# A change to a kernel

A Trainium2 kernel in Tile. Each change is traced through the code before it is run; then its result is given, and at the end why.

## The reference

~~~python
import jax, jax.numpy as jnp
from jax import lax
import numpy as np
D_MODEL = 1024
BATCH = 1
SEQ = 2048
DEPTH = 1
A_HEADS = 8
A_HEAD_DIM = 64
A_WIDTH = A_HEADS * A_HEAD_DIM
DILATED_PATTERNS = ((128, 1), (512, 4), (2048, 16))
BLOCK = 128
B_HEADS = 8
B_NOPE_DIM = 64
B_ROPE_DIM = 32
B_V_DIM = 64
B_WIDTH = B_HEADS * B_V_DIM
Q_LORA_RANK = 256
KV_LORA_RANK = 128
ROPE_THETA = 10000.0
MIX_WIDTH = A_WIDTH + B_WIDTH
IN_SPLITS = (A_WIDTH, A_WIDTH, A_WIDTH, A_WIDTH, Q_LORA_RANK, KV_LORA_RANK, B_ROPE_DIM, B_WIDTH)
IN_WIDTH = A_WIDTH * 4 + Q_LORA_RANK + KV_LORA_RANK + B_ROPE_DIM + B_WIDTH
LN_EPS = 1e-5
RMS_EPS = 1e-6
DEEPNORM_ALPHA = (2 * DEPTH) ** 0.25
DEEPNORM_BETA = (8 * DEPTH) ** -0.25
kernel_name = "hybrid_dilated_mla_deepnorm"
def _split(h, sizes):
    out, start = [], 0
    for sz in sizes:
        out.append(h[..., start:start + sz])
        start += sz
    return out
def _rmsnorm(t, g):
    t32 = t.astype(jnp.float32)
    t32 = t32 * lax.rsqrt(jnp.mean(t32 * t32, axis=-1, keepdims=True) + RMS_EPS)
    return (t32 * g.astype(jnp.float32)).astype(t.dtype)
def _layernorm(t, g, b):
    t32 = t.astype(jnp.float32)
    mu = jnp.mean(t32, axis=-1, keepdims=True)
    var = jnp.mean(jnp.square(t32 - mu), axis=-1, keepdims=True)
    y = (t32 - mu) * lax.rsqrt(var + LN_EPS)
    return y * g.astype(jnp.float32) + b.astype(jnp.float32)
def _alibi_slopes(n_heads):
    return 2.0 ** (-8.0 * jnp.arange(1, n_heads + 1, dtype=jnp.float32) / n_heads)
def _rope_tables(seq_len, dim):
    inv_freq = ROPE_THETA ** (-jnp.arange(0, dim, 2, dtype=jnp.float32) / dim)
    ang = jnp.arange(seq_len, dtype=jnp.float32)[:, None] * inv_freq[None, :]
    ang = jnp.concatenate([ang, ang], axis=-1)
    return jnp.cos(ang), jnp.sin(ang)
def _apply_rope(t, cos, sin):
    half = t.shape[-1] // 2
    rot = jnp.concatenate([-t[..., half:], t[..., :half]], axis=-1)
    return t * cos + rot * sin
def _dilated_pattern(q, k, v, slopes, window, dilation):
    bsz, S, H, Dh = q.shape
    W = window // dilation
    n = S // dilation
    nb = -(-n // BLOCK)
    n_pad = nb * BLOCK
    n_prev = -(-W // BLOCK)
    span = (n_prev + 1) * BLOCK
    def residues(t):
        return t.reshape(bsz, n, dilation, H, Dh).transpose(0, 2, 1, 3, 4)
    qs = jnp.pad(residues(q), ((0, 0), (0, 0), (0, n_pad - n), (0, 0), (0, 0)))
    qs = qs.reshape(bsz, dilation, nb, BLOCK, H, Dh)
    def key_band(t):
        t = jnp.pad(residues(t), ((0, 0), (0, 0), (n_prev * BLOCK, n_pad - n), (0, 0), (0, 0)))
        t = t.reshape(bsz, dilation, nb + n_prev, BLOCK, H, Dh)
        return jnp.concatenate([t[:, :, i:i + nb] for i in range(n_prev + 1)], axis=3)
    kw, vw = key_band(k), key_band(v)
    qi = jnp.arange(BLOCK)[:, None]
    kj = jnp.arange(span)[None, :]
    rel = qi + n_prev * BLOCK - kj
    kpos = jnp.arange(nb)[:, None, None] * BLOCK - n_prev * BLOCK + kj[None]
    valid = (rel >= 0)[None] & (rel <= W)[None] & (kpos >= 0)
    bias = -slopes[:, None, None] * (rel * dilation).astype(jnp.float32)[None]
    s = jnp.einsum('brnqhd,brnkhd->brnhqk', qs, kw) * (Dh ** -0.5) + bias
    s = jnp.where(valid[:, None], s, -jnp.inf)
    m = jnp.max(s, axis=-1)
    p = jnp.exp(s - m[..., None])
    l = jnp.sum(p, axis=-1)
    acc = jnp.einsum('brnhqk,brnkhd->brnqhd', p, vw)
    def back(t):
        t = t.reshape((bsz, dilation, n_pad) + t.shape[4:])[:, :, :n]
        t = jnp.moveaxis(t, 1, 2)
        return t.reshape((bsz, S) + t.shape[3:])
    return back(acc), back(m.transpose(0, 1, 2, 4, 3)), back(l.transpose(0, 1, 2, 4, 3))
def _dilated_mixture(q, k, v):
    slopes = _alibi_slopes(q.shape[2])
    parts = [_dilated_pattern(q, k, v, slopes, w, d) for (w, d) in DILATED_PATTERNS]
    m_all = jnp.max(jnp.stack([pm for (_, pm, _) in parts], axis=0), axis=0)
    num = 0.0
    den = 0.0
    for acc, pm, pl in parts:
        wgt = jnp.exp(pm - m_all)
        num = num + acc * wgt[..., None]
        den = den + pl * wgt
    return num / den[..., None]
def _mla_attention(q_nope, q_rope, k_nope, k_rope, v):
    bsz, S, H, _ = q_nope.shape
    nb = S // BLOCK
    scale = (B_NOPE_DIM + B_ROPE_DIM) ** -0.5
    qn = jnp.moveaxis(q_nope.reshape(bsz, nb, BLOCK, H, -1), 1, 0)
    qr = jnp.moveaxis(q_rope.reshape(bsz, nb, BLOCK, H, -1), 1, 0)
    kpos = jnp.arange(S)
    def block(args):
        qn_b, qr_b, b = args
        s = (jnp.einsum('bqhd,bkhd->bhqk', qn_b, k_nope)
             + jnp.einsum('bqhd,bkd->bhqk', qr_b, k_rope)) * scale
        qpos = b * BLOCK + jnp.arange(BLOCK)
        s = jnp.where((kpos[None, :] <= qpos[:, None])[None, None], s, -jnp.inf)
        p = jax.nn.softmax(s, axis=-1)
        return jnp.einsum('bhqk,bkhd->bqhd', p, v)
    o = lax.map(block, (qn, qr, jnp.arange(nb)))
    return jnp.moveaxis(o, 0, 1).reshape(bsz, S, H, -1)
def setup_inputs(seed: int = 0) -> dict:
    key = jax.random.key(seed)
    ks = jax.random.split(key, 9)
    f32 = jnp.float32
    x = jax.random.normal(ks[0], (BATCH, SEQ, D_MODEL), f32)
    w_in = jax.random.normal(ks[1], (D_MODEL, IN_WIDTH), f32) * D_MODEL ** -0.5
    q_norm_g = 1.0 + 0.02 * jax.random.normal(ks[2], (Q_LORA_RANK,), f32)
    w_uq = jax.random.normal(ks[3], (Q_LORA_RANK, B_HEADS * (B_NOPE_DIM + B_ROPE_DIM)), f32) * Q_LORA_RANK ** -0.5
    kv_norm_g = 1.0 + 0.02 * jax.random.normal(ks[4], (KV_LORA_RANK,), f32)
    w_ukv = jax.random.normal(ks[5], (KV_LORA_RANK, B_HEADS * (B_NOPE_DIM + B_V_DIM)), f32) * KV_LORA_RANK ** -0.5
    w_o = jax.random.normal(ks[6], (MIX_WIDTH, D_MODEL), f32) * (MIX_WIDTH ** -0.5) * DEEPNORM_BETA
    ln_g = 1.0 + 0.02 * jax.random.normal(ks[7], (D_MODEL,), f32)
    ln_b = 0.02 * jax.random.normal(ks[8], (D_MODEL,), f32)
    return {"x": x, "w_in": w_in, "q_norm_g": q_norm_g, "w_uq": w_uq, "kv_norm_g": kv_norm_g,
            "w_ukv": w_ukv, "w_o": w_o, "ln_g": ln_g, "ln_b": ln_b}
def reference(x, w_in, q_norm_g, w_uq, kv_norm_g, w_ukv, w_o, ln_g, ln_b):
    bsz, S, _ = x.shape
    f32 = jnp.float32
    cos, sin = _rope_tables(S, B_ROPE_DIM)
    for _ in range(DEPTH):
        h = x @ w_in
        a_q, a_k, a_v, a_gate, c_q, c_kv, k_rope, b_gate = _split(h, IN_SPLITS)
        shp = (bsz, S, A_HEADS, A_HEAD_DIM)
        a_out = _dilated_mixture(a_q.reshape(shp).astype(f32), a_k.reshape(shp).astype(f32),
                                 a_v.reshape(shp).astype(f32))
        a_out = a_out.reshape(bsz, S, A_WIDTH).astype(x.dtype) * jax.nn.silu(a_gate)
        q = (_rmsnorm(c_q, q_norm_g) @ w_uq).reshape(bsz, S, B_HEADS, B_NOPE_DIM + B_ROPE_DIM)
        kv = (_rmsnorm(c_kv, kv_norm_g) @ w_ukv).reshape(bsz, S, B_HEADS, B_NOPE_DIM + B_V_DIM)
        q_nope = q[..., :B_NOPE_DIM].astype(f32)
        q_rope = _apply_rope(q[..., B_NOPE_DIM:].astype(f32), cos[:, None, :], sin[:, None, :])
        k_nope = kv[..., :B_NOPE_DIM].astype(f32)
        v = kv[..., B_NOPE_DIM:].astype(f32)
        k_r = _apply_rope(k_rope.astype(f32), cos, sin)
        b_out = _mla_attention(q_nope, q_rope, k_nope, k_r, v)
        b_out = b_out.reshape(bsz, S, B_WIDTH).astype(x.dtype) * jax.nn.silu(b_gate)
        y = jnp.concatenate([a_out, b_out], axis=-1) @ w_o
        x = _layernorm(DEEPNORM_ALPHA * x.astype(f32) + y.astype(f32), ln_g, ln_b).astype(x.dtype)
    return x
_drawn_inputs = setup_inputs
def setup_inputs(seed=0):
    import zlib
    import numpy as np
    out = dict(_drawn_inputs(seed))
    spreads = {}
    factors = {'q_norm_g': 8.0, 'w_uq': 2.702, 'kv_norm_g': 8.0, 'ln_g': 2.862, 'ln_b': 2.991}
    for name, (base, spread) in spreads.items():
        noise = np.random.default_rng([zlib.crc32(name.encode()), seed]).standard_normal(out[name].shape)
        drawn = base * np.exp(spread * noise) if base else spread * noise
        out[name] = __import__('jax').numpy.asarray(drawn.astype(out[name].dtype))
    for name, factor in factors.items():
        out[name] = (out[name] * factor).astype(out[name].dtype)
    return out
~~~

## The kernel

This version passes the check below. Parts that the changes do not touch are left out, as marked.

~~~python
from collections import deque
from contextlib import ExitStack
import numpy as np
import concourse.bass as bass
import concourse.tile as tile
from concourse import mybir
F32 = mybir.dt.float32
F32R = mybir.dt.float32r
BF16 = mybir.dt.bfloat16
AF = mybir.ActivationFunctionType
ALU = mybir.AluOpType
AX = mybir.AxisListType
# ... lines 13 to 15 left out
S = 2048
D = 1024
KT = D // P
NC = 4
CH = S // NC
NB = S // P
HEADS = 8
PAIRS = HEADS // 2
NEG = -1.0e30
# ... lines 25 to 32 left out
TA = 0.22
TB = 0.28
TC = 0.22
TD = 0.25
K1T = (4, 6, 8)
WOT = (16, 18.5, 21, 26.5, 25.5, 28)
# ... lines 39 to 44 stand in the diff
KT3 = (1, 2, 13, 14, 15, 16)
T2 = 0.4
G2 = 1
AD = lambda kb, h: kb % 3 == 1
PV = 0
EPD = 1
EPL = 0
WP = 0
WL = 2
OB = 2
LEAD4 = 98
ALPHA = 2.0 ** 0.25
SCALE_B = 96.0 ** -0.5
INV_FREQ = [
    "0x1.0000000000000p+0", "0x1.1feb340000000p-1", "0x1.43d1360000000p-2", "0x1.6c310e0000000p-3",
    "0x1.99999a0000000p-4", "0x1.ccab860000000p-5", "0x1.030dc40000000p-5", "0x1.235a720000000p-6",
    "0x1.47ae140000000p-7", "0x1.7089380000000p-8", "0x1.9e7c6e0000000p-9", "0x1.d22a500000000p-10",
    "0x1.0624de0000000p-10", "0x1.26d42c0000000p-11", "0x1.4b96be0000000p-12", "0x1.74eea60000000p-13",
# ... lines 63 to 68 stand in the diff
    out, in_ = (f32(t) if t.dtype == F32R else t for t in (out, in_))
    eng.dma_start(out=out, in_=in_)
def strip(ap):
    return ap.rearrange("p (r i) -> p i r", r=16)
def flat(ap):
    return ap
# ... lines 75 to 89 left out
class Order:
# ... lines 91 to 96 left out
    def _pin(self, ins):
        if self.prev is not None:
            self.tc.add_manual_dep(
                ins.ins, self.prev.name,
                mybir.DependencyInfo(mybir.DependencyClass.NoSync, mybir.DependencyReason.DATA), reason="order")
        self.prev = ins.ins
    def matmul(self, out, lhsT, rhs, start, stop):
        self._pin(self.tc.nc.tensor.matmul(out, lhsT, rhs, start=start, stop=stop))
# ... lines 105 to 119 left out
class InOrder:
    def __init__(self, tc, engine):
        self.tc, self.engine, self.prev = tc, engine, None
    def __getattr__(self, name):
        def call(*args, **kwargs):
            ins = getattr(self.engine, name)(*args, **kwargs)
            if self.prev is not None:
                self.tc.add_manual_dep(
                    ins.ins, self.prev.name,
                    mybir.DependencyInfo(mybir.DependencyClass.NoSync, mybir.DependencyReason.DATA), reason="order")
# ... lines 130 to 132 left out
def body(ctx, tc, a, out):
    nc = tc.nc
    pe, act = Order(tc), InOrder(tc, nc.scalar)
    dram = ctx.enter_context(tc.tile_pool(name="dram", bufs=1, space=DRAM))
    def scratch(name, shape):
        return dram.tile(shape, F32, name=name)
    aqn, aqh, aql = (scratch(n, [512, S]) for n in ("aqn", "aqh", "aql"))
    akh, akl = scratch("akh", [512, S]), scratch("akl", [512, S])
    cnh, cnl = scratch("cnh", [384, S]), scratch("cnl", [384, S])
    ali = scratch("ali", [HEADS, 5, S])
    av = scratch("av", [S, 512])
    gat = scratch("gat", [D, S])
    qnh, qnl = scratch("qnh", [512, S]), scratch("qnl", [512, S])
    qrh, qrl = scratch("qrh", [256, S]), scratch("qrl", [256, S])
    knh, knl = scratch("knh", [512, S]), scratch("knl", [512, S])
    ssq, rms = scratch("ssq", [2, S]), scratch("rms", [2, S])
    krh, krl = scratch("krh", [32, S]), scratch("krl", [32, S])
    bv = scratch("bv", [S, 512])
    mixd = scratch("mixd", [D, S])
    mdr = scratch("mdr", [PAIRS, 3, 2, S])
    nmd = scratch("nmd", [PAIRS, 2, S])
    sums = scratch("sums", [2 * PAIRS * NC, 2, CH])
    const = ctx.enter_context(tc.tile_pool(name="const", bufs=1))
    ident = const.tile([P, P], F32, name="ident")
    dma(nc.scalar, out=ident, in_=a["ident"])
    identb = const.tile([P, P], BF16, name="identb")
    nc.vector.tensor_copy(identb, ident)
    ones = const.tile([P, 64], F32, name="ones")
    nc.vector.memset(ones, 1.0)
    msk = const.tile([P, 3, 512], BF16, name="msk")
    mxb = const.tile([P, 512], BF16, name="mxb")
    bigp = ctx.enter_context(tc.tile_pool(name="bigp", bufs=1))
    def big(shape, dt, name):
        return bigp.tile(shape, dt, tag="big", name=name, bufs=16)
    def three(o, lh, ll, rh, rl, n):
# ... lines 168 to 178 left out
    def load_pair(p, sync=nc.sync, room=None):
        d = {}
        cols = slice(p * P, (p + 1) * P)
        def rows(h):
            return slice((2 * p + h) * 64, (2 * p + h) * 64 + 64)
        def kx(h):
            t = d["KX", h] = big([P, S], F32R, "KX")
            dma(sync, out=t[0:64, :], in_=akh[rows(h), :])
            dma(sync, out=t[64:128, :], in_=akl[rows(h), :])
        def qx(h):
            t = d["QX", h] = big([P, S], F32R, "QX")
            dma(sync, out=t[0:64, :], in_=aql[rows(h), :])
            dma(sync, out=t[64:128, :], in_=aqh[rows(h), :])
        def ky(h):
            t = d["KY", h] = big([67, S], F32R, "KY")
            dma(sync, out=t[0:64, :], in_=akh[rows(h), :])
            dma(sync, out=t[64:67, :], in_=ali[2 * p + h, 0:3, :])
        def qy(h):
            t = d["QY", h] = big([67, S], F32R, "QY")
            dma(sync, out=t[0:64, :], in_=aqh[rows(h), :])
            dma(sync, out=t[64:66, :], in_=ali[2 * p + h, 3:5, :])
            dma(sync, out=t[66:67, :], in_=nmd[p, h : h + 1, :])
        def vb():
            t = d["vb"] = room() if room else big([P, NB, P], F32, "vb")
            for c in range(4):
                dma(sync, out=t[:, 4 * c : 4 * c + 4, :],
                    in_=av.rearrange("(c j v) d -> c j v d", c=4, v=4)[c, :, :, cols])
        def vc():
            t = d["vc"] = big([P, NB, P], F32, "vc")
            dma(sync, out=t, in_=av.rearrange("(j r) d -> j r d", r=16)[:, :, cols])
# ... lines 209 to 212 left out
    with ExitStack() as p1:
        wp = p1.enter_context(tc.tile_pool(name="wp", bufs=2))
        ps = p1.enter_context(tc.tile_pool(name="ps", bufs=1, space=PSUM))
        xraw = [big([P, 4, CH], F32, f"xr{g}") for g in range(2)]
        wraw = [big([P, 2, KT, P], F32, f"wr{g}") for g in range(2)]
        xt = []
        def room_x(c):
            xt.append([[big([P, 4, CH], F32R, f"x{w}{c}{g}") for g in range(2)] for w in "hl"])
# ... lines 221 to 228 left out
        def load_w(j, pool=None, tags=("wh", "wl"), parts=1):
# ... lines 230 to 233 left out
            for i in range(parts):
                ks = slice(i * n, (i + 1) * n)
                t = wp.tile([P, KT, P], F32, tag="ws", name="ws")
                dma(nc.sync, out=t[:, ks], in_=a["wi"][j][:, ks])
                nc.scalar.copy(h[:, ks], t[:, ks])
                nc.gpsimd.tensor_sub(l[:, ks], t[:, ks], f32(h[:, ks]))
            return h, l
        def m_tile(w, c):
            o = mm()
            run(three(o, lambda k: w[0][:, k, :], lambda k: w[1][:, k, :],
                      lambda k: xh(c, k), lambda k: xl(c, k), KT))
            return o
        def spill(st, o, hi_d, lo_d, rows, cols, scale=1.0):
            h = st.tile([P, CH], F32R, tag="hi", name="hi")
# ... lines 248 to 250 left out
            dma(nc.sync, out=hi_d[rows, cols], in_=h)
            dma(nc.sync, out=lo_d[rows, cols], in_=l)
        def spill_times(st, o, r, hi_d, lo_d, rows, cols):
            t = st.tile([P, CH], F32, tag="sc", name="sc", bufs=SCB)
            nc.vector.tensor_mul(t, o, r)
            spill(st, t, hi_d, lo_d, rows, cols)
        def spill_q(st, o, rows, cols):
            h = st.tile([P, CH], F32R, tag="hi", name="hi")
# ... lines 259 to 263 left out
            dma(nc.sync, out=aqn[rows, cols], in_=h)
            dma(nc.sync, out=aqh[rows, cols], in_=hs)
            dma(nc.sync, out=aql[rows, cols], in_=l)
# ... lines 267 to 269 left out
        with ExitStack() as p1a:
            sm = p1a.enter_context(tc.tile_pool(name="sm", bufs=1))
            st = p1a.enter_context(tc.tile_pool(name="sta", bufs=3))
            def load_x(c):
# ... lines 274 to 280 left out
                def split(k):
                    t = st[k - k % 2][:, k % 2, :]
                    act.copy(xh(c, k), t)
                    eng = nc.vector if c == 0 or k == 7 or (c == 1 and k % 2) else nc.gpsimd
                    eng.tensor_sub(xl(c, k), t, f32(xh(c, k)))
# ... lines 286 to 289 left out
            w3.append((wp.tile([P, KT, P], F32R, tag="wh", name="wh"), wp.tile([P, KT, P], F32R, tag="wl", name="wl")))
# ... lines 291 to 313 left out
            late = deque()
            for c in range(NC):
# ... lines 316 to 329 left out
                for j in range(3):
# ... lines 331 to 334 left out
                    for _ in range(min(len(late), 2) if c else 0):
                        late.popleft()()
                    if j != 1:
                        v = ps.tile([1, CH], F32, tag="nm", name="nm", bufs=2)
# ... lines 339 to 344 left out
                    late.append(square_sum)
            first = load_w(MT["ak"][0])
            while late:
                late.popleft()()
# ... lines 349 to 367 left out
        with ExitStack() as p1v:
# ... lines 369 to 371 left out
            for hf in range(2):
# ... lines 373 to 379 left out
                wvs.append(wv)
            keys(st, 0, first)
            inverse_roots()
            for hf in range(2):
# ... lines 384 to 386 left out
                for n in range(NB):
# ... lines 388 to 390 left out
                    run(three(o[:, 0:272], lambda k: xh(c, k)[:, blk], lambda k: xl(c, k)[:, blk],
# ... lines 392 to 410 left out
            dma(nc.sync, out=h, in_=cnh[j * P : (j + 1) * P, cols])
            l = pool.tile([P, CH], F32R, tag=f"cl{j}", name="cl", bufs=bufs)
            dma(nc.sync, out=l, in_=cnl[j * P : (j + 1) * P, cols])
            return h, l
        with ExitStack() as p1k:
            up = p1k.enter_context(tc.tile_pool(name="upk", bufs=1))
            st = p1k.enter_context(tc.tile_pool(name="stk", bufs=3))
            for h in range(4):
                cols = slice(h * CH, (h + 1) * CH)
                af = st.tile([5 * HEADS, CH], F32, tag="v", name="af", bufs=2)
                dma(nc.sync, out=af, in_=a["ali"][:, cols])
                ar = st.tile([5 * HEADS, CH], F32R, tag="hi", name="ar")
                nc.scalar.copy(ar, af)
                dma(nc.sync, out=ali.rearrange("h r s -> (h r) s")[:, cols], in_=ar)
            wukv = load_up(up, "wukv", 1024)
            cosk = up.tile([P, NB, 32], F32, name="cosk")
            dma(nc.scalar, out=cosk, in_=a["cosk"])
            sink = up.tile([P, NB, 32], F32, name="sink")
            dma(nc.scalar, out=sink, in_=a["sink"])
            krs = st.tile([P, NB, 32], F32, tag="sc", name="krs", bufs=SCB)
            nc.gpsimd.tensor_mul(krs[:, :, 0:16], kr[:, :, 16:32], sink[:, :, 0:16])
            nc.gpsimd.tensor_mul(krs[:, :, 16:32], kr[:, :, 0:16], sink[:, :, 16:32])
            nc.gpsimd.tensor_mul(kr, kr, cosk)
# ... lines 434 to 436 left out
            def ukv(c):
                cols = slice(c * CH, (c + 1) * CH)
                ck = []
                def load():
                    ck.append(load_cn(up, 2, c, 2))
                    r = up.tile([P, CH], F32, tag="rk", name="rk", bufs=2)
                    dma(nc.sync, out=r, in_=rms[1, cols].partition_broadcast(P))
                    ck.append(r)
                def up_k(m):
                    ckh, ckl = ck[0]
                    o = mm()
                    drain(three(o, lambda k: wukv[0][:, m * P : (m + 1) * P], lambda k: wukv[1][:, m * P : (m + 1) * P],
                                lambda k: ckh, lambda k: ckl, 1))
                    spill_times(st, o, ck[1], knh, knl, slice(m * P, (m + 1) * P), cols)
                def up_v(b):
# ... lines 452 to 454 left out
                    drain(three(o, lambda k: ckh[:, blk], lambda k: ckl[:, blk],
# ... lines 456 to 463 left out
                def rot():
# ... lines 465 to 467 left out
                    h = st.tile([P, CH], F32R, tag="hi", name="kh")[0:32, :]
# ... lines 469 to 475 left out
            items = []
            work[0][0]()
            for c in range(NC):
                items += work[c][1][:2] + ([work[c + 1][0]] if c + 1 < NC else []) + work[c][1][2:]
            pe.plan(items, 8 * 24 - 6)
# ... lines 481 to 486 left out
        with ExitStack() as p1q:
# ... lines 488 to 490 left out
            def uq(c):
                cols = slice(c * CH, (c + 1) * CH)
                pre, rot = [], {}
                def load():
                    pre.extend([load_cn(up, 0, c, 2), load_cn(up, 1, c, 2)])
                    for n in ("cosq", "sinq"):
                        t = up.tile([P, CH], F32, tag=n, name=n)
                        dma(nc.sync, out=t, in_=a[n][:, cols])
                        pre.append(t)
                def up_q(m):
                    cn, (cos, sin), r = pre[0:2], pre[2:4], pre[4]
                    o = mm()
                    drain(three(o, lambda k: wuq[0][:, k * 768 + m * P : k * 768 + (m + 1) * P],
# ... lines 504 to 518 left out
                def load_r():
                    r = up.tile([P, CH], F32, tag="rq", name="rq")
                    dma(nc.sync, out=r, in_=rms[0, cols].partition_broadcast(P))
                    pre.append(r)
                up4, up5, *ups = (lambda m=m: up_q(m) for m in (4, 5, 0, 1, 2, 3))
                return load, [load_r, up4, ups[0], lambda: spill_rot(4), up5, ups[1], lambda: spill_rot(5), *ups[2:]]
            for i in range(4):
# ... lines 526 to 530 left out
                if i == 1:
                    work = [uq(c) for c in range(NC)]
                    items = []
# ... lines 534 to 540 left out
        with ExitStack() as p1g:
            gp = p1g.enter_context(tc.tile_pool(name="gp", bufs=1))
# ... lines 543 to 546 left out
            def guard(p):
# ... lines 548 to 559 left out
                def fill(kh, qh, m):
                    for h in range(2):
# ... lines 562 to 570 left out
                        for r in range(16):
                            todo.append((n3(q, r), n3(k, r), P, e - 4, m[:, 2, h * 16 + r :]))
                def block(g):
                    o = ps.tile([P, 512], F32, tag="nm", name="mx", bufs=2)
                    for i, (q, k, n, e, dst) in enumerate(todo[g : g + 2]):
                        pe.matmul(o[:, i * 256 : i * 256 + n], q, k, start=True, stop=True)
                    for i, (q, k, n, e, dst) in enumerate(todo[g : g + 2]):
                        oi = o[:, i * 256 : i * 256 + n]
                        nc.vector.tensor_tensor_reduce(
                            out=oi, in0=oi, in1=bias[:, e, 256 - n : 256], scale=1.0,
                            scalar=-3.0e38, op0=ALU.add, op1=ALU.max, accum_out=dst[:, 0:1])
                def last():
                    m = tiles[2]
                    o = mm()
                    for pat in range(3):
                        pe.transpose(o[0:32, pat * P : (pat + 1) * P], m[:, pat, :],
                                     ident if pat == 2 else perm[:, pat, :])
                    t = gp.tile([32, 3, P], F32, tag="mt", name="mt")
                    nc.scalar.mul(t, o[0:32, 0 : 3 * P].rearrange("p (a b) -> p a b", a=3), -1.0)
                    dst = mdr[p, 0].rearrange("h (c r b i) -> b (h c) r i", c=4, r=16, b=4)
                    for b in range(4):
                        dma(nc.sync, out=dst[b], in_=t[b * 8 : b * 8 + 8, 0, :].rearrange("p (r i) -> p r i", i=8))
                    dst = mdr[p, 1].rearrange("h (c u v i) -> v (h c) u i", c=4, u=4, v=4)
                    for v in range(4):
                        dma(nc.sync, out=dst[v], in_=t[v * 8 : v * 8 + 8, 1, :].rearrange("p (u i) -> p u i", u=4))
                    dst = mdr[p, 2].rearrange("h (c r i) -> h r c i", c=4, r=16)
                    for h in range(2):
                        dma(nc.sync, out=dst[h], in_=t[h * 16 : h * 16 + 16, 2, :].rearrange("p (c i) -> p c i", c=4))
                    u = gp.tile([32, 3, P], F32, tag="mu", name="mu")
                    dma(nc.sync, out=u, in_=mdr[p].rearrange("a h (s j) -> (h s) a j", j=P))
                    nm = gp.tile([32, P], F32R, tag="nmx", name="nmx")
                    nc.vector.tensor_tensor(out=u[:, 0, :], in0=u[:, 0, :], in1=u[:, 1, :], op=ALU.min)
                    nc.vector.tensor_tensor(out=nm, in0=u[:, 0, :], in1=u[:, 2, :], op=ALU.min)
                    dma(nc.sync, out=nmd[p].rearrange("h (s j) -> (h s) j", j=P), in_=nm)
                return load, [(lambda g=g: block(g)) for g in range(0, 96, 2)], last
            first, loads = load_pair(0)
# ... lines 607 to 610 left out
            for n, (i, c) in enumerate(seq):
# ... lines 612 to 617 left out
                if n == 12:
                    nc.vector.memset(mxb[:, 0:384], 0.0)
                    for dst, src, w_ in [(msk[:, k, :], a["mst"][:, k, :], 512) for k in range(3)] + [(mxb[:, 384:512], a["mxm"], 128)]:
                        t = gp.tile([P, CH], F32, tag="v", name="mst", bufs=3)
                        dma(nc.sync, out=t[:, 0:w_], in_=src)
                        nc.gpsimd.tensor_copy(dst, t[:, 0:w_])
                if n == GFIRST:
                    items = []
                    for p, (_, blocks, last) in enumerate(work):
                        items += blocks + ([work[p + 1][0]] if p + 1 < PAIRS else []) + [pause] * 3 + [last]
                        items += [pause] * GPAUSE
                    pe.plan(items, (30 - GFIRST) * 24 - 1)
                o = m_tile(w[i], c)
                if n == 30:
                    gl = big([P, 2, CH], F32, "gl")
# ... lines 633 to 641 left out
    with ExitStack() as p24:
        ep = p24.enter_context(tc.tile_pool(name="ep", bufs=1))
        ps = p24.enter_context(tc.tile_pool(name="ps2", bufs=1, space=PSUM))
# ... lines 645 to 651 left out
        def later(units, f):
            due.append([units, f])
# ... lines 654 to 659 left out
        held = []
        def chain(stream, g, three=False):
            stream = list(stream)
            for n in range(0, len(stream), g):
                two = stream[n : n + g]
                for s_, r_, w in two:
# ... lines 666 to 672 stand in the diff
                if not k:
                    pe.tick(left)
                held.extend(r_ for _, r_, _ in two)
        def finish():
            while held:
                held.pop(0)()
# ... lines 679 to 684 left out
        cut = lambda lo, hi: (lambda o: o[:, lo:hi])
        def pv(o, vt, items, es, first, last):
            for i, (of, blk, lo, hi) in enumerate(items):
                for h in range(2):
                    pe.matmul(of(o[64 * h : 64 * h + 64, :]), vt[:, blk, 64 * h : 64 * h + 64], es[h][:, lo:hi],
                              start=(first and i == 0), stop=(last and i == len(items) - 1))
        def divide(acc, cols, y, view, i, then):
# ... lines 692 to 700 left out
            def invert():
                dve.reciprocal(u, u)
                dma(sp, out=sums[i].rearrange("h (p j) -> (h p) j", j=8), in_=u)
                later(1.5, spread)
            def spread():
                dma(sp, out=r, in_=sums[i].unsqueeze(1).to_broadcast([2, 64, CH]))
                later(1.5, finish)
            def finish():
                dve.tensor_mul(view(y), view(y), r if view is flat else strip(r))
                later(1, then)
            later(1, invert)
        def attend(p, d):
            acc, osum = [], []
# ... lines 714 to 729 stand in the diff
                es, box = [], []
                def s_(i, w):
                    es.append([])
                    for h in range(2):
                        es[i].append(scores(h, specs[i][0], specs[i][1]))
                        pe.tick(w * T2)
                def r_(i):
                    if i == 0:
                        box.append(ps.tile([P, 512], F32, tag="o", name="o", bufs=OB))
# ... lines 739 to 741 left out
                for i in range(len(specs)):
                    stream.append((lambda w, i=i: s_(i, w), lambda i=i: r_(i), 1.0))
            for v in range(4):
# ... lines 745 to 750 left out
                        u * 128, (u + 1) * 128) for u in range(4)], "vc")
                def finish(o, es, v=v):
                    if v == 0:
                        acc.extend(ep.tile([P, S], F32, tag="acc", name="acc", bufs=2) for _ in range(2))
                        osum.extend(ep.tile([P, 512], F32, tag="osum", name="osum", bufs=5) for _ in range(4))
                    for h in range(2):
# ... lines 757 to 764 stand in the diff
                        nc.vector.tensor_copy(dst, ov[:, c])
                unit([t1, t2, t3], finish)
            for c in range(4):
                n = 4 * c
                t1 = (0, [(K1(n), Q1(n, 2), 256), (K1(n + 2), Q1(n + 2, 2), 256)],
# ... lines 770 to 772 left out
                if c:
                    t2[1].append((K1(n - 1), Q1(n, 1), 128))
                    t2[2].append((cut(0, 128), n - 1, 384, 512))
                def finish(o, es, c=c):
                    for h in range(2):
                        dst = acc[h][:, c * CH : (c + 1) * CH].rearrange("p (r b i) -> p b r i", r=16, b=4)
                        x1, x2 = (e[h].rearrange("p (b r i) -> p b r i", b=4, r=16) for e in es)
                        eng = nc.gpsimd if h < WP or (h < WL and p == PAIRS - 1) else nc.vector
                        eng.tensor_add(dst, dst, x1)
                        eng.tensor_add(dst[:, 1:4], dst[:, 1:4], x2[:, 0:3])
                        if c:
                            eng.tensor_add(dst[:, 0], dst[:, 0], x2[:, 3])
                    dst = osum[c].rearrange("p (r b i) -> p b r i", r=16, b=4)
                    nc.vector.tensor_add(dst, dst, o.rearrange("p (b r i) -> p b r i", b=4, r=16))
                    later(W1, lambda: epilogue(c))
# ... lines 788 to 796 left out
        def load_k2(p, h):
            t = big([P, S], F32R, "k2")
            ks[p, 2, h] = t
            dma(sp, out=t[0:64, :], in_=knh[(2 * p + h) * 64 : (2 * p + h) * 64 + 64, :])
            dma(sp, out=t[64:128, :], in_=krh.unsqueeze(0).to_broadcast([2, 32, S]))
        def load_k1(p, h):
            t = big([P, S], F32R, "k1")
            ks[p, 1, h] = t
            rows = slice((2 * p + h) * 64, (2 * p + h) * 64 + 64)
            dma(sp, out=t[0:64, :], in_=knh[rows, :])
            dma(sp, out=t[64:128, :], in_=knl[rows, :])
        def load_v(p):
            t = big([P, NB, P], F32, "vl")
            ks[p, "v"] = t
            dma(sp, out=t, in_=bv.rearrange("(n p) d -> p n d", p=P)[:, :, p * P : (p + 1) * P])
        def load_k3():
            t = big([P, S], F32R, "k3")
            ks[3] = t
            for h in range(2):
                dma(sp, out=t[64 * h : 64 * h + 32, :], in_=krl)
                dma(sp, out=t[64 * h + 32 : 64 * h + 33, :], in_=ali[0, 1:2, :])
# ... lines 818 to 823 left out
        def load_q(p, Q):
            cols = slice(Q * CH, (Q + 1) * CH)
            t = big([P, 4, CH], F32R, "ql")
            q3 = quarter()
            n, r = slice(p * P, (p + 1) * P), slice(p * 64, (p + 1) * 64)
            for rows, hs, src in ((slice(0, 64), slice(2, 4), qnh[n]), (slice(64, 96), slice(2, 4), qrh[r]),
                                  (slice(96, 128), slice(2, 4), qrl[r]), (slice(0, 64), slice(0, 2), qnl[n]),
                                  (slice(64, 128), slice(0, 2), qnh[n])):
                dma(sp, out=t[rows, hs, :], in_=src[:, cols].rearrange("(h d) s -> d h s", h=2))
# ... lines 833 to 836 left out
        ks, qs = {}, {}
        def guard3(i):
            p, Q = steps[i]
            box = {}
            def load():
                qs[i] = load_q(p, Q)
                box["m"] = ep.tile([P, 8, 4], F32, tag="m", name="m3", bufs=2)
            def one(h, j, kc):
                q2, k2, m = qs[i][1], [ks[p, 2, h] for h in range(2)], box["m"]
# ... lines 846 to 849 left out
                dst = m[:, h * 4 + j, kc : kc + 1]
                if kc < Q:
                    dve.tensor_reduce(out=dst, in_=o, op=ALU.max, axis=AX.X)
                else:
                    dve.tensor_tensor_reduce(
                        out=o[:, 0:n], in0=o[:, 0:n], in1=mxb[:, 512 - n : 512], scale=1.0, scalar=-3.0e38,
                        op0=ALU.add, op1=ALU.max, accum_out=dst)
# ... lines 857 to 870 left out
        def attend3(i):
# ... lines 872 to 904 left out
            def r_(kb):
                lo, n = span(kb)
                if kb == 0:
                    box.append(ps.tile([P, 512], F32, tag="o", name="o3", bufs=OB))
# ... lines 909 to 913 left out
                for h in range(2):
                    eng = dve if AD(kb, h) else nc.gpsimd
# ... lines 916 to 923 left out
            def epilogue():
                cols = slice(Q * CH, (Q + 1) * CH)
                rows = slice(512 + p * P, 512 + (p + 1) * P)
# ... lines 927 to 935 left out
        for i, (p, Q) in enumerate(steps):
            load, units, last = guard3(i)
            head = [load]
            if Q == NC - 1 and p:
                head = [lambda p=p: load_k2(p, 0), lambda p=p: load_k2(p, 1), load]
# ... lines 941 to 984 left out
        order = [6, 7, 4, 5, 2, 3, 0, 1]
        def load_wo(g):
            for hl in range(2):
                wo[hl].append(big([P, 2, D], F32R, "wo"))
# ... lines 989 to 994 left out
            for x in range(4):
                later(2.5 + x / 2, lambda x=x: split(x // 2, slice(x % 2 * 512, x % 2 * 512 + 512)))
        def load_mix(g):
            t = ep.tile([P, KT, 256], F32, tag="va", name="mf", bufs=2) if g == order[0] else big([P, KT, 256], F32, "mf")
            dma(sp, out=t, in_=mixd.rearrange("(k p) s -> p k s", p=P)[:, :, g * 256 : (g + 1) * 256])
            h = big([P, KT, 256], F32R, "mh")
            l = ep.tile([P, KT, 256], F32R, tag="acc", name="ml", bufs=2) if g == order[0] else big([P, KT, 256], F32R, "ml")
# ... lines 1002 to 1004 left out
            for k in range(0, KT, 2):
                later(MXT + k / 4, lambda k=k: split(k))
            return h, l
        def load_rows(n):
            t = (big([P, 2, D], F32, "xz") if n % 2 else ep.tile([P, 2, D], F32, tag="acc", name="xz", bufs=2))
# ... lines 1010 to 1012 left out
        for i, (p, Q) in enumerate(steps):
            units += weight[i]
            pe.plan(ahead(units), weight[i])
            if Q == NC - 2 and p + 1 < PAIRS:
                for t, f in zip(K1T, (lambda p=p: load_k1(p + 1, 0), lambda p=p: load_k1(p + 1, 1), lambda p=p: load_v(p + 1))):
                    later(t, f)
            if i == len(steps) - 4:
                mix = []
                for t, f in zip(WOT, [lambda g=g: load_wo(g) for g in range(4)] + [
                        lambda: mix.append(load_mix(order[0])), lambda: mix.append(load_rows(2 * order[0]))]):
                    later(t, f)
# ... lines 1024 to 1056 left out
        for i, g in enumerate(order):
            mh, ml = cur
            for b in range(2):
                n = 2 * g + b
                t = xz
                if b == 0 or i < 7:
                    xz = load_rows(n + 1 if b == 0 else 2 * order[i + 1])
                if b == 0 and i < 7:
                    cur = load_mix(order[i + 1])
                blk = slice(b * P, (b + 1) * P)
                end = i == 7 and b == 1
                stt = ep.tile([P, 4, 6], F32, tag="st", name="st4", bufs=2)
                parts = [(x, x + 256) for x in range(0, D, 256)] if end else [(0, CH), (CH, D)]
                for x, (lo, hi) in enumerate(parts):
                    fs = slice(lo, hi)
                    y = spsum()[:, 0 : hi - lo]
                    drain(three(y, lambda k: mh[:, k, blk], lambda k: ml[:, k, blk],
                                lambda k: wo[0][k // 2][:, k % 2, fs], lambda k: wo[1][k // 2][:, k % 2, fs], KT))
                    nc.vector.scalar_tensor_tensor(out=t[:, 1, fs], in0=t[:, 0, fs], scalar=ALPHA, in1=y,
                                                   op0=ALU.mult, op1=ALU.add)
# ... lines 1077 to 1082 stand in the diff
    ang = (np.arange(S, dtype=f)[:, None] * inv[None, :]).astype(np.float64)
    cos, sin = np.cos(ang).astype(f), np.sin(ang).astype(f)
    cos = np.concatenate([cos, cos], 1)
    sin = np.concatenate([-sin, sin], 1)
    order = np.arange(S).reshape(4, 32, 16).transpose(0, 2, 1).reshape(-1)
    c = {}
    c["cosq"], c["sinq"] = np.tile(cos.T, (4, 1)), np.tile(sin.T, (4, 1))
    for n, v in (("cosk", cos), ("sink", sin)):
        c[n] = v.reshape(NB, P, 32).transpose(1, 0, 2)
    j = np.arange(P)
    j1 = j.reshape(8, 16).T.reshape(-1)
    j2 = j.reshape(32, 4).T.reshape(-1)
    st = []
    for q in (j1, j2, j):
        cur = np.where(j[:, None] <= q[None, :], 0.0, NEG)
        prev = np.where(j[:, None] >= q[None, :], 0.0, NEG)
        st.append(np.concatenate([cur, cur if q is j else prev] * 2, 1))
    c["mst"] = np.stack(st, 1)
    c["mxm"] = np.where(j[:, None] >= j[None, :], 0.0, NEG)
    rel = j[:, None] + 128 - np.arange(256)[None, :]
    c["bias"] = np.stack([np.where((rel >= 0) & (rel <= 128), -8.0 * 2.0 ** -e * rel, NEG) for e in range(-3, 9)], 1)
    c["perm"] = np.stack([j[:, None] == q[None, :] for q in (j1, j2)], 1)
    rows, one = [], np.ones(S)
    for h in range(HEADS):
        k = 8.0 * 2.0 ** -(h + 1) * np.arange(S)
        q = 8.0 * 2.0 ** -(h + 1) * order
        rows += [k, one, one, one, -q]
    c["ali"] = np.stack(rows, 0)
    c["ident"] = np.eye(P, dtype=f)
    return {k: np.ascontiguousarray(v.astype(f)) for k, v in c.items()}
def layout(x, w_in, q_norm_g, w_uq, kv_norm_g, w_ukv, w_o, ln_g, ln_b):
    x, w_in = np.asarray(x)[0], np.asarray(w_in)
    w_uq, w_ukv, w_o = np.asarray(w_uq), np.asarray(w_ukv), np.asarray(w_o)
    d = {"x": x}
    d["xs"] = x.reshape(4, CH, KT, P).transpose(0, 3, 2, 1)
    cols = np.concatenate([w_in[:, 2048:2432], w_in[:, 512:1024], w_in[:, 0:512], w_in[:, 1536:2048], w_in[:, 2464:2976]], 1)
    d["wi"] = cols.reshape(KT, P, NMT, P).transpose(2, 1, 0, 3)
    wv = np.concatenate([w_in[:, 1024:1536], w_in[:, 2432:2464]], 1)
    d["wv"] = wv.reshape(KT, P, 2, 272).transpose(2, 1, 0, 3)
    q = w_uq.reshape(256, HEADS, 96)
    q = np.concatenate([q[:, :, :64].reshape(256, 512), q[:, :, 64:].reshape(256, 256)], 1)
    d["wuq"] = q.reshape(2, P, 768).transpose(1, 0, 2).reshape(P, 1536)
    kv = w_ukv.reshape(128, HEADS, 128)
    d["wukv"] = np.concatenate([kv[:, :, :64].reshape(128, 512), kv[:, :, 64:].reshape(128, 512)], 1)
    d["wo"] = w_o.reshape(KT, P, D).transpose(1, 0, 2)
    d["gain"] = np.concatenate([np.asarray(q_norm_g), np.asarray(kv_norm_g)]).reshape(3, P).T
    d["lng"], d["lnb"] = np.asarray(ln_g), np.asarray(ln_b)
    return {k: np.ascontiguousarray(v) for k, v in d.items()}
def kernel(**inputs):
# ... lines 1132 to 1135 left out
    aps = {k: nc.dram_tensor(k, v.shape, mybir.dt.from_np(v.dtype), kind="ExternalInput").ap() for k, v in arrays.items()}
    out = nc.dram_tensor("out_0_dram", (S, D), F32, kind="ExternalOutput").ap()
# ... lines 1138 to 1140 left out
    return r.results[0]["out_0_dram"].reshape(1, S, D)
~~~

## The check

Each version is built for the chip and then run in the instruction-level simulator with its race detector on. The run must end, and the outputs must be finite and agree with the reference within bounds. A version can fail by a data race, a semaphore race, a deadlock, NaN or inf, wrong values, a read of memory that it has not written, or a refusal by the build. The simulator fills memory that was never written with NaN and refuses most reads of bytes that still belong to an earlier tile. Tile gives a tile its slot at its first write; tiles of one tag take their slots in the order in which the code first writes them, while other ready work may be reordered; a deadlock over slots is found when the kernel is built.

## Change 1, to the kernel above

~~~diff
--- before.py
+++ after.py
@@ -39,6 +39,9 @@
 MARG = 2.5
 MXT = 3
 SPL = 8
+UADD = 2
+LAG = 1
+LATE = lambda p, which, h: p < 3 or which
 XSB = 2
 W1 = 1
 LT = (1, 2, 3, 4, 5, 6, 7, 14, 13, 20, 26)
@@ -63,6 +66,7 @@
 ]
 MT = {"cq": (0, 1), "ckv": (2,), "ak": (3, 4, 5, 6), "aq": (7, 8, 9, 10), "ag": (11, 12, 13, 14), "bg": (15, 16, 17, 18)}
 NMT = 19
+DBG = None
 def f32(ap):
     return ap.bitcast(F32)
 def dma(eng, out, in_):
@@ -666,7 +670,7 @@
                     s_(w)
                     go_on(w)
                 left = sum(w for _, _, w in two) * (1 - (TA + TB + TC if three else 2 * T2))
-                k = len(held)
+                k = max(0, len(held) - (0 if three else LAG))
                 for i in range(k):
                     held.pop(0)()
                     pe.tick(left * (1 - TD if i else TD) if k == 2 and three else left / k)
@@ -714,16 +718,31 @@
             def scores(h, which, blocks):
                 n = sum(w for _, _, w in blocks)
                 s = spsum()
-                pe.matmul(s[:, 0:n], identb, msk[:, which, 0:n], start=True, stop=False)
+                late = LATE(p, which, h)
+                if not late:
+                    pe.matmul(s[:, 0:n], identb, msk[:, which, 0:n], start=True, stop=False)
                 for kq in ("X", "Y"):
                     kt_, qt = d["K" + kq, h], d["Q" + kq, h]
                     off = 0
                     for i, (kf, qf, w) in enumerate(blocks):
-                        pe.matmul(s[:, off : off + w], kf(kt_), qf(qt), start=False,
+                        pe.matmul(s[:, off : off + w], kf(kt_), qf(qt), start=bool(late and kq == "X" and i == 0),
                                   stop=(kq == "Y" and i == len(blocks) - 1))
                         off += w
                 e = exps()
                 act.activation(e[:, 0:n], s[:, 0:n], AF.Exp, scale=0.125)
+                if late:
+                    pat = ((1, 16), (16, 8)), ((1, 4), (4, 32)), ((1, 128),)
+                    for first, sign in ((0, 1), (1, -1)) if which < 2 else ((0, 1),):
+                        m = n // 128
+                        v = e[:, 0:n].rearrange("p (b j) -> p b j", j=128)[:, first::2] if which < 2 else (
+                            e[:, 0:n].rearrange("p (b j) -> p b j", j=128))
+                        w = v.shape[1]
+                        if which < 2:
+                            v = v.rearrange("p b (r i) -> p b r i", r=pat[which][0][1])
+                            v = v if w > 1 else v[:, 0]
+                        nc.gpsimd.affine_select(out=v, in_=v, compare_op=ALU.is_ge, fill=0.0, base=0,
+                                                pattern=[[0, w]] * (w > 1) + [[sign * x, y] for x, y in pat[which]],
+                                                channel_multiplier=-sign)
                 return e
             stream = []
             def unit(specs, finish):
@@ -757,8 +776,9 @@
                         dst = acc[h].rearrange("p (c u v i) -> p v c u i", c=4, u=4, v=4)[:, v]
                         x1, x2 = (e[h].rearrange("p (c u i) -> p c u i", c=4, u=4) for e in es[0:2])
                         x3 = es[2][h].rearrange("p (u c i) -> p c u i", c=4, u=4)
-                        nc.gpsimd.tensor_add(dst, x1, x3)
-                        nc.gpsimd.tensor_add(dst[:, 1:4], dst[:, 1:4], x2[:, 0:3])
+                        eng = nc.vector if h < UADD else nc.gpsimd
+                        eng.tensor_add(dst, x1, x3)
+                        eng.tensor_add(dst[:, 1:4], dst[:, 1:4], x2[:, 0:3])
                     ov = o.rearrange("p (c u i) -> p c u i", c=4, u=4)
                     for c in range(4):
                         dst = osum[c].rearrange("p (u v i) -> p v u i", u=4, v=4)[:, v]
@@ -1077,6 +1097,10 @@
                     nc.vector.bn_stats(out=stt[:, x, :], in_=t[:, 1, fs])
                     go_on(4 / len(parts))
                 norm(n, t, stt[:, 0 : len(parts), :], 768 if end else CH)
+    if DBG is not None:
+        loc = locals()
+        for nm, ap in DBG.items():
+            nc.sync.dma_start(out=ap, in_=loc[nm])
 def constants():
     f = np.float32
     inv = np.array([float.fromhex(v) for v in INV_FREQ], dtype=f)
~~~

### Trace

1. The hunks in order:
- Constants `UADD = 2`, `LAG = 1` and `LATE`, a lambda of `p, which, h`.
- `DBG = None`.
- `chain`: `k` becomes `max(0, len(held) - (0 if three else LAG))`. It touches PE order and the lifetimes of the exp tiles.
- `scores`: where `late`, the mask matmul goes and the first X matmul starts the bank. After the exp, `affine_select` on GpSimd edits `e` in place.
- The pattern-2 `finish`: adds into `acc` move from GpSimd to `eng`, which is the vector engine for both heads.
- Tail: an optional DMA of locals.

2. `LATE` is true for p = 0, 1, 2 always. For p = 3 it is true for which = 1, 2 and false for which = 0. In that false case the matmul with `identb` still has `start=True`, and `bool(late and ...)` gives False afterwards, so the old path is unchanged.

3. Does one start suffice for several blocks in a bank? Take `t1` in the c loop, with widths 256 and 256. X block 0 has start=True on columns 0..255, and X block 1 has start=False on 256..511. The Trainium skill, on PSUM, states that `first_mm` clears the bits of the whole 2 KiB bank over the written quadrants. The output has 128 partitions, so all four quadrants are cleared. Block 1 then finds clear bits and overwrites, and both Y matmuls accumulate. `self._pin` keeps this order on PE. No stale sum survives.

4. Do the query orders of the selection match the old mask? In `j1 = j.reshape(8, 16).T.reshape(-1)`, index r*8+i holds r + 16i. `pat[0]` is `(1, 16), (16, 8)` over a view with r=16, which gives r + 16i. In `j2`, index r*32+i holds r + 4i, and `(1, 4), (4, 32)` with r=4 agrees. For which = 2 the pattern is `(1, 128)`, plain j.

5. Signs. With sign 1 the value is q - partition, kept where >= 0, which is the old `j[:, None] <= q`. With sign -1 it is partition - q, the old `j >= q`. The old mask row repeats `[cur, prev]` twice, or all `cur` for which = 2. `first::2` with first 0 selects blocks 0 and 2, and with first 1 selects blocks 1 and 3. The third pattern loops once over all m blocks with sign 1. These agree.

6. Short tiles: is the odd group right at c = 0? The append `t2[1].append((K1(n - 1), Q1(n, 1), 128))` is skipped there. The finish uses `x2[:, 0:3]` and reads x2[3] only `if c`, so three blocks remain and n = 384. For first = 0, w = 2 and the pattern has `[0, 2]` plus two dims. For first = 1, w = 1, so `v[:, 0]` drops the dim and the pattern drops `[0, w]`. The counts match: 1*16*8 = 128. The middle trip c = 2 has n = 512 and w = 2 both times, 256 elements each. The operand is partition plus at most three free dims, in SBUF; GpSimd never touches PSUM here.

7. Does the unmasked exponent stay finite? KY row 64 holds 8*slope*k against a row of ones, and a ones row meets -8*slope*q. With `scale=0.125` the bias is slope*(k - q). Head 0 has slope 0.5. Pattern 1 in the current block reaches 0.5*127 = 63.5. Pattern 2 reaches 0.5*508 = 254, and pattern 3 reaches 0.5*127*16 = 1016. The row maximum comes from valid keys only, since `bias` holds NEG elsewhere. So exp overflows fp32 to +inf in future-key entries of `e`, for p = 0 at least.

8. Can that inf reach a sum? The overflow lies only where k > q in a current block, exactly the entries replaced by `fill=0.0`. A select discards its input, whereas multiplying by zero would give NaN. Previous blocks have k < q, so their bias is negative. The input scores are finite, so no NaN arises from inf - inf. What remains is whether the check objects to a transient inf inside `e`. Its stated condition is that outputs be finite, and the run call is left out. This stays a genuine risk.

9. Ordering of the in-place write: ScalarE writes `e`, GpSimd rewrites it, then PE (`pv`) and the vector adds read it. All are accesses of one tile, so semaphores are generated between them. The two selects touch alternate blocks, and each lane's data stays in its own partition, so no Q7 core reads what another core wrote.

10. The lag. If attention is chained with `G2` = 1, item 0 sees held = [] and k = 0, so the loop with the division does not run and `if not k: pe.tick(left)` ticks. Item 1 sees held = [0] and k = 0. Item 2 sees [0, 1], so k = 1 and item 0 is popped. The steady state is the same with one extra item held. `finish()` drains whatever remains. Order of pops is still FIFO, so `box.append` at i == 0 precedes its later users.

11. Could the extra item deadlock on slots? A three-item unit keeps 6 exp tiles until its finish, and the next unit's items 0 and 1 add 4 before that pop, making 10 instead of 8. The buffer count of `exps` is left out. If fewer exist, the exp waits for the finish. PE nevertheless needs only score PSUM to pass that point and issue the held PV, whose own `e` tiles are already written. The vector adds then run and release the slots. Blocking would need score PSUM to run short too, and that count is unseen. No cycle follows from the printed lines.

12. A held PV may read `vc` of the old pair after later loads are issued. The closure keeps its own `d`, and slot release depends on all accessors, so the bytes are not overwritten early.

13. `eng = nc.vector if h < UADD` is vector for h = 0 and 1. The operands are SBUF fp32 tiles starting at partition 0, which is legal. `acc` is written by `tensor_add(dst, x1, x3)` at each v before the c-loop reads it. With `DBG` None the tail adds nothing.

14. Weighing: mask geometry, bank start and lag all close. The riskiest new access is the GpSimd rewrite of `e` containing overflowed entries, closed by `fill=0.0` over exactly those entries. The alternative is E, if the simulator rejects an intermediate inf; next is D, from hidden buffer counts. The forecast is a pass, with reserve.

Verdict before the run: it passes the check (chance of passing: 62 in 100).

### Result

The version produced NaN or inf.

~~~text
NonfiniteError: dt.float32@s_5752_set:[[512, 128], [1, 512]]_acted has 6946 nonfinite elements, 10.5987548828125%
~~~

## Trying a fix

Steps 7 and 8 found it. The 6946 of 128 × 512 values fit p = 0, which = 1, head 0: 2(k - q) above about 88.7 gives 6972. Overflowing tiles need the mask before `AF.Exp`; `LATE` selects those, leaving safe tiles to GpSimd.

~~~diff
--- before.py
+++ after.py
@@ -42,5 +42,5 @@
 UADD = 2
 LAG = 1
-LATE = lambda p, which, h: p < 3 or which
+LATE = lambda p, which, h: p >= which and (p < 3 or which)
 XSB = 2
 W1 = 1
~~~

Dilation is 4 to the power which, and a pair's larger slope is 0.5 / 4^p, so p >= which bounds the future bias at 63.5. Content would need about 25 more to overflow fp32, which is unlikely. The excluded tiles return to the matmul with `identb` that passed before. A race after the first exp, or slots held longer by `LAG`, could still show; the build already accepted the latter once. Chance of passing: 84 in 100.

The patched version passed the check.

The pass confirms that the unmasked tiles which the patch returns to the matmul caused the nonfinite values, and a chip was not used. It proves no other hunk alone. The patch cures the fault: no tile whose position bias can itself overflow is exponentiated unmasked. It gives up the late select on three of eleven combinations of `p` and `which`, in which both heads could overflow. Eight stay late. The 63.5 bounds only the bias; the scores' margin rests on these inputs.

## Why change 1 failed

The deciding rule is the check's: "NaN or inf" is a failure, and, as this result indicates, also in an intermediate value. Before the change, the `identb`/`msk` matmul added `NEG` to the scores before `AF.Exp`, so future keys gave 0 however steep their bias. Harm on a chip was not run; if the Pool select discards an inf input, only the checker objects.

The trace in hindsight. Step 7 derived the overflow correctly, and step 8 then set it aside as a risk. Step 8 says "Its stated condition is that outputs be finite, and the run call is left out". That reads only half of the check. The list of failures names "NaN or inf" without limiting it to outputs. With exponents of 254 and 1016 already on the page, an inf in `e` followed on every schedule, since ScalarE writes `e` before any select can touch it.

Step 8 also took it as known that the select discards its input; no printed line settles that for the Pool instruction.

Step 14 named `fill=0.0` as the closing line, but that line runs after the faulty value exists.

The slot worry of step 11 is not what was reported. The patched version keeps `LAG = 1`, the vector adds and the late selects where the bias is small enough, and it passed.

To carry over. When a mask moves from before an exp to after it, bound the unmasked exponent for the steepest head and widest stride. If it exceeds about 88.7 in fp32, the exp's own result is inf, and a check that covers intermediate values fails whatever a later select does.
